# A change to a kernel

A Trainium2 kernel in Tile for eight cores. Each change is traced through the code before it is run; then its result is given, and at the end why.

## The reference

~~~python
import math
import jax, jax.numpy as jnp
from jax import lax
import numpy as np
D_MODEL = 1024
BATCH = 1
SEQ = 1024
DEPTH = 1
CHUNK = 64
D_MIX = D_MODEL
POOL_W = D_MIX // 2
POOL_WINDOWS = (2, 4, 8, 16)
N_POOL = len(POOL_WINDOWS)
POOL_GROUP = POOL_W // N_POOL
ATT_W = D_MIX - POOL_W
N_HEADS = 8
HEAD_DIM = ATT_W // N_HEADS
LEFT_CHUNKS = 8
BAND = (LEFT_CHUNKS + 1) * CHUNK
MAX_REL = 128
N_REL = 2 * MAX_REL + 1
D_FF = 2816
CONV_K = 3
PLE_DIM = 256
IN_COLS = POOL_W + 3 * ATT_W
EPS = 1e-6
kernel_name = "hybrid_pool_chunkattn_convffn_ple"
def rmsnorm(x, g):
    xf = x.astype(jnp.float32)
    y = xf * lax.rsqrt(jnp.mean(xf * xf, axis=-1, keepdims=True) + EPS)
    return (y * g.astype(jnp.float32)).astype(x.dtype)
def pool_mixer(u, w, b, scale):
    B, S, _ = u.shape
    ug = u.reshape(B, S, N_POOL, POOL_GROUP).astype(jnp.float32)
    cs = jnp.cumsum(ug, axis=1)
    cs = jnp.concatenate([jnp.zeros_like(cs[:, :1]), cs], axis=1)
    t = jnp.arange(S)
    pooled = []
    for gi, win in enumerate(POOL_WINDOWS):
        start = jnp.maximum(t + 1 - win, 0)
        cnt = (t + 1 - start).astype(jnp.float32)
        s = cs[:, t + 1, gi] - cs[:, start, gi]
        pooled.append(s / cnt[None, :, None])
    y = (jnp.stack(pooled, axis=2) - ug).astype(u.dtype)
    y = jnp.einsum('bsgc,gcd->bsgd', y, w) + b.reshape(N_POOL, POOL_GROUP)
    return y.reshape(B, S, POOL_W) * scale
def _rel_index():
    i = np.arange(CHUNK)[:, None]
    j = np.arange(BAND)[None, :]
    dist = i + LEFT_CHUNKS * CHUNK - j
    return (np.clip(dist, -MAX_REL, MAX_REL) + MAX_REL).astype(np.int32)
def chunk_attention(q, k, v, rel_bias):
    B, S, H, Dh = q.shape
    nc = S // CHUNK
    pad = LEFT_CHUNKS * CHUNK
    kp = jnp.pad(k, ((0, 0), (pad, 0), (0, 0), (0, 0)))
    vp = jnp.pad(v, ((0, 0), (pad, 0), (0, 0), (0, 0)))
    bias = rel_bias.astype(jnp.float32)[:, _rel_index()]
    qc = q.reshape(B, nc, CHUNK, H, Dh).transpose(1, 0, 2, 3, 4)
    scale = 1.0 / math.sqrt(Dh)
    band_pos = jnp.arange(BAND)
    def one_chunk(args):
        c, qb = args
        kb = lax.dynamic_slice_in_dim(kp, c * CHUNK, BAND, axis=1)
        vb = lax.dynamic_slice_in_dim(vp, c * CHUNK, BAND, axis=1)
        s = jnp.einsum('bqhd,bkhd->bhqk', qb, kb).astype(jnp.float32) * scale + bias
        valid = band_pos + c * CHUNK >= pad
        s = jnp.where(valid[None, None, None, :], s, -jnp.inf)
        pr = jax.nn.softmax(s, axis=-1).astype(vb.dtype)
        return jnp.einsum('bhqk,bkhd->bqhd', pr, vb)
    out = lax.map(one_chunk, (jnp.arange(nc), qc))
    return out.transpose(1, 0, 2, 3, 4).reshape(B, S, H * Dh)
def causal_dwconv(h, w, b):
    S = h.shape[1]
    hp = jnp.pad(h, ((0, 0), (CONV_K - 1, 0), (0, 0)))
    y = hp[:, 0:S] * w[0]
    for kk in range(1, CONV_K):
        y = y + hp[:, kk:kk + S] * w[kk]
    return y + b
def setup_float32(seed: int = 0) -> dict:
    key = jax.random.key(0)
    ks = jax.random.split(key, 20)
    f32 = jnp.float32
    nrm = lambda k, shape, s: (jax.random.normal(k, shape, f32) * s).astype(f32)
    return {
        "x": nrm(ks[0], (BATCH, SEQ, D_MODEL), 1.0),
        "p": nrm(ks[1], (DEPTH, BATCH, SEQ, PLE_DIM), 1.0),
        "norm_mix_g": 1.0 + nrm(ks[2], (DEPTH, D_MODEL), 0.02),
        "w_in": nrm(ks[3], (DEPTH, D_MODEL, IN_COLS), D_MODEL ** -0.5),
        "pool_w": nrm(ks[4], (DEPTH, N_POOL, POOL_GROUP, POOL_GROUP), POOL_GROUP ** -0.5),
        "pool_b": nrm(ks[5], (DEPTH, POOL_W), 0.01),
        "pool_scale": 1.0 + nrm(ks[6], (DEPTH, POOL_W), 0.1),
        "rel_bias": nrm(ks[7], (DEPTH, N_HEADS, N_REL), 0.5),
        "w_out": nrm(ks[8], (DEPTH, D_MIX, D_MODEL), 0.5 * D_MIX ** -0.5),
        "norm_ffn_g": 1.0 + nrm(ks[9], (DEPTH, D_MODEL), 0.02),
        "w_up": nrm(ks[10], (DEPTH, D_MODEL, 2 * D_FF), D_MODEL ** -0.5),
        "conv_w": nrm(ks[11], (DEPTH, CONV_K, D_FF), CONV_K ** -0.5),
        "conv_b": nrm(ks[12], (DEPTH, D_FF), 0.01),
        "w_down": nrm(ks[13], (DEPTH, D_FF, D_MODEL), 0.5 * D_FF ** -0.5),
        "norm_ple_g": 1.0 + nrm(ks[14], (DEPTH, D_MODEL), 0.02),
        "w_ple_gate": nrm(ks[15], (DEPTH, D_MODEL, D_MODEL), D_MODEL ** -0.5),
        "b_ple_gate": nrm(ks[16], (DEPTH, D_MODEL), 0.01),
        "w_ple": nrm(ks[17], (DEPTH, PLE_DIM, D_MODEL), 0.5 * PLE_DIM ** -0.5),
        "final_g": 1.0 + nrm(ks[18], (D_MODEL,), 0.02),
    }
def reference_float32(x, p, norm_mix_g, w_in, pool_w, pool_b, pool_scale, rel_bias, w_out,
              norm_ffn_g, w_up, conv_w, conv_b, w_down, norm_ple_g, w_ple_gate,
              b_ple_gate, w_ple, final_g):
    B, S, _ = x.shape
    h = x
    for i in range(DEPTH):
        hn = rmsnorm(h, norm_mix_g[i])
        z = hn @ w_in[i]
        u = z[..., :POOL_W]
        q, k, v = jnp.split(z[..., POOL_W:], 3, axis=-1)
        q = q.reshape(B, S, N_HEADS, HEAD_DIM)
        k = k.reshape(B, S, N_HEADS, HEAD_DIM)
        v = v.reshape(B, S, N_HEADS, HEAD_DIM)
        a = pool_mixer(u, pool_w[i], pool_b[i], pool_scale[i])
        o = chunk_attention(q, k, v, rel_bias[i])
        h = h + jnp.concatenate([a, o], axis=-1) @ w_out[i]
        hn = rmsnorm(h, norm_ffn_g[i])
        up = hn @ w_up[i]
        gt, val = up[..., :D_FF], up[..., D_FF:]
        gt = causal_dwconv(gt, conv_w[i], conv_b[i])
        h = h + (jax.nn.gelu(gt, approximate=False) * val) @ w_down[i]
        hn = rmsnorm(h, norm_ple_g[i])
        gate = jax.nn.sigmoid(hn @ w_ple_gate[i] + b_ple_gate[i])
        h = h + gate * (p[i] @ w_ple[i])
    return rmsnorm(h, final_g)
_drawn_inputs = setup_float32
def setup_float32(seed=0):
    import zlib
    import numpy as np
    out = dict(_drawn_inputs(seed))
    spreads = {}
    factors = {'norm_mix_g': 8.0,
     'pool_b': 42.288,
     'rel_bias': 3.711,
     'norm_ffn_g': 6.795,
     'conv_b': 39.396,
     'norm_ple_g': 64.0,
     'b_ple_gate': 64.0,
     'final_g': 8.423,
     'p': 2.801,
     'w_ple_gate': 4.211,
     'w_ple': 2.81}
    for name, (base, spread) in spreads.items():
        noise = np.random.default_rng([zlib.crc32(name.encode()), seed]).standard_normal(out[name].shape)
        drawn = base * np.exp(spread * noise) if base else spread * noise
        out[name] = __import__('jax').numpy.asarray(drawn.astype(out[name].dtype))
    for name, factor in factors.items():
        out[name] = (out[name] * factor).astype(out[name].dtype)
    return out
def setup_inputs():
    return {k: jnp.asarray(v).astype(jnp.bfloat16) for k, v in setup_float32(0).items()}
def reference(**inputs):
    out = reference_float32(**{k: v.astype(jnp.float32) for k, v in inputs.items()})
    return jax.tree.map(lambda v: v.astype(jnp.bfloat16), out)
~~~

## The kernel

This version passes the check below.

~~~python
import numpy as np
import ml_dtypes
import concourse.bass as bass
import concourse.tile as tile
from concourse import mybir
BF = mybir.dt.bfloat16
FP = mybir.dt.float16
F32 = mybir.dt.float32
I32 = mybir.dt.int32
ACT = mybir.ActivationFunctionType
ALU = mybir.AluOpType
AX = mybir.AxisListType
EPS = 1e-6
SYNC = mybir.DependencyInfo(mybir.DependencyClass.Sync, mybir.DependencyReason.DATA)
NEG = -1e30
WINDOWS = (2, 4, 8, 16)
def input_shard_spec():
    c8 = ("core_a", "core_b", "hbm")
    return {
        "rel_bias": (None, c8, None),
        "conv_w": (None, None, c8),
        "conv_b": (None, c8),
    }
def _pool_tables():
    tab = np.zeros((8, 128, 3, 128), np.float32)
    tp = np.arange(128)[:, None]
    t = np.arange(128)[None, :]
    for r in range(8):
        win = WINDOWS[r // 2]
        inside = (tp <= t) & (tp > t - win)
        eye = (tp == t).astype(np.float32)
        tab[r, :, 0] = inside / win - eye
        tab[r, :, 1] = ((tp - 128) > t - win) / win
        tab[r, :, 2] = inside / np.minimum(t + 1, win) - eye
    return tab.reshape(8, 128, 384).astype(ml_dtypes.bfloat16)
def _consts():
    c = np.zeros((128, 3, 128), np.float32)
    c[:, 0] = np.eye(128)
    c[:, 1] = np.eye(128)[::-1]
    c[:, 2] = 1.0
    return c.reshape(128, 384).astype(ml_dtypes.bfloat16)
def _aug():
    a = np.zeros((4, 1024), np.float32)
    half = (np.arange(1024) % 128) >= 64
    a[0] = 1.0
    a[1] = np.where(half, -60000.0, 0.0)
    a[2] = 1.0
    a[3] = np.where(half, 0.0, 60000.0)
    return a.astype(np.float16)
def kernel(tc, ins, outs):
    nc = tc.nc
    out = outs[0]
    tab_d = nc.inline_tensor(_pool_tables(), name="pool_tab")
    const_d = nc.inline_tensor(_consts(), name="const_tab")
    aug_d = nc.inline_tensor(_aug(), name="aug_tab")
    ext_d = nc.dram_tensor("ext_bias", [1, 512], BF)
    pid = nc.sync.partition_id()
    me = bass.ds(pid, 1)
    pid2 = nc.scalar.partition_id()
    DMA = nc.sync.dma_start
    DMA2 = nc.scalar.dma_start
    DMA3 = nc.gpsimd.dma_start
    with (
        tc.sbuf_pool(name="sb", bufs=1) as sb,
        tc.sbuf_pool(name="w2", bufs=2) as w2,
        tc.psum_pool(name="pp", bufs=1) as pp,
    ):
        n_ps = [0]
        def ps(shape, dt=F32):
            n_ps[0] += 1
            return pp.tile(shape, dt, name=f"ps{n_ps[0]}", tag="ps", bufs=4)
        def psS(shape, dt=F32):
            n_ps[0] += 1
            return pp.tile(shape, dt, name=f"psS{n_ps[0]}", tag="S", bufs=2)
        big = sb.tile([128, 8192], BF, name="big")
        bigxv = big[:].bitcast(FP).rearrange("p (h k r i) -> p h k r i", h=2, r=8, k=8)
        bigv = big[:].rearrange("p (h k r i) -> p h k r i", h=2, r=8, k=8)
        xnTo = sb.tile([128, 2, 8, 64], FP, name="xnTo")
        msend = [sb.tile([128, 8, 64], BF, name=f"msend{h}") for h in range(2)]
        mrecv = [sb.tile([128, 8, 64], BF, name=f"mrecv{h}") for h in range(2)]
        hn = [sb.tile([128, 8, 64], BF, name=f"hn{h}") for h in range(2)]
        gsend = [[sb.tile([128, 8, 64], BF, name=f"gsend{h}{j}") for j in range(3)] for h in range(2)]
        grecv = [[sb.tile([128, 8, 64], BF, name=f"grecv{h}{j}") for j in range(3)] for h in range(2)]
        otok = sb.tile([128, 1024], BF, name="otok")
        FN = (128, 128, 96)
        shared = [big[:]] + [m[:] for m in mrecv] + [g[:] for hh in grecv for g in hh]
        with (
            tc.collective(replica_groups=[list(range(8))], shared_outs=shared, sems=20) as cc,
            tc.manual_schedule(),
        ):
            sems = list(cc.sems)
            si = 0
            def after(dma, ins):
                tc.add_manual_dep(dma.ins, ins.ins.name, SYNC, reason="load_order")
                return dma
            def send_all(dst, src, pat):
                nonlocal si
                n = cc.remote_dma_broadcast_einops(dst, src, remote_sem=sems[si], repeat=pat)
                cc.wait_inc(sems[si], n, acquire=[dst])
                si += 1
            def a2a(dst, src):
                nonlocal si
                n = cc.remote_dma_broadcast_einops(dst, src, remote_sem=sems[si], rearrange="R p S i -> S p R i")
                cc.wait_inc(sems[si], n, acquire=[dst])
                si += 1
            def rsqrt(dst, src, x, t):
                nc.vector.tensor_scalar(x, src, 1.0 / 1024, EPS, ALU.mult, ALU.add)
                nc.vector.tensor_scalar(dst.bitcast(I32), x.bitcast(I32), -0.5, float(0x5F3759DF), ALU.mult, ALU.add)
                for _ in range(2):
                    nc.vector.scalar_tensor_tensor(t, dst, -0.5, dst, ALU.mult, ALU.mult)
                    nc.vector.tensor_tensor(t, t, x, ALU.mult)
                    nc.vector.scalar_tensor_tensor(dst, t, 1.5, dst, ALU.add, ALU.mult)
            C3 = 0.375**0.5
            def rsqrt3(dst, src, x, t):
                nc.vector.tensor_scalar(x, src, 1.0 / 1024, EPS, ALU.mult, ALU.add)
                nc.vector.tensor_scalar(dst.bitcast(I32), x.bitcast(I32), -0.5, float(0x5F3759DF), ALU.mult, ALU.add)
                nc.vector.scalar_tensor_tensor(t, dst, C3, dst, ALU.mult, ALU.mult)
                nc.vector.tensor_tensor(t, t, x, ALU.mult)
                nc.vector.scalar_tensor_tensor(t, t, -10.0 / 3.0 * C3, t, ALU.add, ALU.mult)
                nc.vector.scalar_tensor_tensor(dst, t, 1.875, dst, ALU.add, ALU.mult)
            def bc(col, n=64):
                return col.unsqueeze(2).to_broadcast([128, col.shape[-1], n])
            warm = sb.tile([128, 2], F32, name="warm")
            nc.vector.memset(warm[:], 0.0)
            wz = w2.tile([128, 640], BF, name="wz", tag="PT")
            nc.vector.memset(wz[:], 0.0)
            nc.scalar.activation(warm[:, 0:1], warm[:, 1:2], ACT.Exp)
            def warm_pe(n):
                z = ps([128, 512])
                for _ in range(n):
                    nc.tensor.matmul(z[:], lhsT=wz[:, 0:128], rhs=wz[:, 0:512], start=True, stop=True)
            cst = sb.tile([128, 384], BF, name="cst")
            DMA2(cst[:], const_d[:])
            ident, anti, ones = cst[:, 0:128], cst[:, 128:256], cst[:, 256:384]
            x_own = sb.tile([128, 1024], BF, name="x_own")
            xv = ins["x"][0].rearrange("(h r t) d -> h r t d", h=2, r=8)
            DMA(x_own[0:64, :], xv[0, me].rearrange("o t d -> (o t) d"))
            DMA2(x_own[64:128, :], xv[1, bass.ds(pid2, 1)].rearrange("o t d -> (o t) d"))
            prm = sb.tile([8, 128], BF, name="prm")
            DMA2(prm[:], ins["norm_mix_g"].rearrange("o (k c) -> (o k) c", c=128))
            prmb = sb.tile([8, 128], BF, name="prmb")
            DMA2(prmb[0:4, :], ins["pool_b"].rearrange("o (k c) -> (o k) c", c=128))
            DMA2(prmb[4:8, :], ins["pool_scale"].rearrange("o (k c) -> (o k) c", c=128))
            DMA2(ext_d[0:1, 0:128], ins["rel_bias"][0, :, 129:257])
            rb = ins["rel_bias"][0, :, 256:257]
            DMA2(ext_d[0:1, 128:256].unsqueeze(2), bass.AP(tensor=rb.tensor, offset=rb.offset, ap=[[1, 1], [0, 128], [1, 1]]))
            prmc = sb.tile([32, 128], BF, name="prmc")
            cvr = sb.tile([4, 352], BF, name="cvr")
            wqk = sb.tile([128, 8, 128], BF, name="wqk")
            wvu = sb.tile([128, 8, 128], BF, name="wvu")
            wi = ins["w_in"][0].rearrange("(k p) c -> p k c", p=128)
            def load_in(dst, base, eng=DMA, p=pid):
                return eng(dst, wi[:, :, bass.ds(p * 64 + base, 64)])
            load_in(wqk[:, :, 0:64], 512)
            pw = sb.tile([128, 4, 128], BF, name="pw")
            DMA(pw[:], ins["pool_w"][0].rearrange("g c d -> c g d"))
            woa = sb.tile([128, 4, 1024], BF, name="woa", tag="w8a")
            wov = ins["w_out"][0, 0:512].rearrange("(g p) d -> p g d", p=128)
            DMA(woa[:, 0:2], wov[:, 0:2])
            DMA(woa[:, 2:4], wov[:, 2:4])
            load_in(wqk[:, :, 64:128], 1024)
            ltab = sb.tile([128, 3, 128], BF, name="ltab")
            H = sb.tile([128, 2, 128], BF, name="H")
            hsrc = ext_d[0:1, 0:256]
            DMA(H[:, 0, :], bass.AP(tensor=hsrc.tensor, offset=0, ap=[[1, 128], [1, 128]]))
            rsrc = ins["rel_bias"][0, :, 1:2]
            DMA(H[:, 1, :], bass.AP(tensor=rsrc.tensor, offset=rsrc.offset, ap=[[1, 128], [1, 128]]))
            QT = sb.tile([128, 1024], FP, name="QT")
            KTn = sb.tile([128, 1024], FP, name="KTn")
            KTf = sb.tile([128, 1024], FP, name="KTf", tag="ktf")
            sc = sb.tile([128, 1], BF, name="sc")
            gts = sb.tile([128, 3, 1032], BF, name="gts")
            nc.gpsimd.memset(sc[:], 1.0)
            nc.gpsimd.memset(QT[64:128, :], 0.0)
            nc.gpsimd.memset(KTf[64:128, :], 0.0)
            DMA3(QT[64:66, :], aug_d[0:2, :])
            DMA3(KTf[64:66, :], aug_d[2:4, :])
            DMA3(sc[64:65, 0:1], ins["rel_bias"][0, :, 256:257])
            nc.gpsimd.memset(KTn[64:128, :], 0.0)
            nc.gpsimd.memset(gts[:, :, 0:8], 0.0)
            warm_pe(12)
            sqx = w2.tile([128, 1024], BF, name="sqx", tag="ct")
            ss = sb.tile([128, 2], F32, name="ss")
            nc.scalar.activation(sqx[:, 0:512], x_own[:, 0:512], ACT.Square, accum_out=ss[:, 0:1])
            nc.vector.scalar_tensor_tensor(sqx[:, 512:1024], x_own[:, 512:1024], 1.0, x_own[:, 512:1024], ALU.mult, ALU.mult, accum_out=ss[:, 1:2])
            rst1 = sb.tile([128, 1], F32, name="rst1")
            rsx1 = sb.tile([128, 1], F32, name="rsx1")
            rstd1 = sb.tile([128, 1], F32, name="rstd1")
            rstt1 = sb.tile([128, 1], F32, name="rstt1")
            nc.vector.tensor_tensor(rst1[:], ss[:, 0:1], ss[:, 1:2], ALU.add)
            identf = sb.tile([128, 128], FP, name="identf")
            nc.vector.tensor_copy(identf[:], ident)
            rsqrt(rstd1[:], rst1[:], rsx1[:], rstt1[:])
            xT = psS([128, 8, 128], BF)
            for k in range(8):
                nc.tensor.transpose(xT[:, k, :], x_own[:, 128 * k : 128 * k + 128], ident)
            prmT = sb.tile([128, 64], F32, name="prmT")
            tpg = ps([128, 64], BF)
            nc.tensor.transpose(tpg[:, 0:8], prm[:], ident[0:8, 0:8])
            nc.scalar.copy(prmT[:, 0:8], tpg[:, 0:8])
            gmix, pb, psc = prmT[:, 0:8], prmT[:, 8:12], prmT[:, 12:16]
            gffn, gple, gfin = prmT[:, 16:24], prmT[:, 24:32], prmT[:, 32:40]
            tpp = ps([128, 4, 128], BF)
            for g in range(4):
                nc.tensor.transpose(tpp[:, g, :], pw[:, g, :], ident)
            warm_pe(2)
            xn = sb.tile([128, 1024], FP, name="xn")
            tx = []
            for q in range(2):
                if q == 0:
                    nc.vector.tensor_scalar(xn[:, 0:512], x_own[:, 0:512], rstd1[:, 0:1], None, ALU.mult)
                else:
                    nc.scalar.activation(xn[:, 512:1024], x_own[:, 512:1024], ACT.Copy, scale=rstd1[:, 0:1])
                tp = ps([128, 4, 128], FP)
                tx.append(tp)
                for k in range(4):
                    nc.tensor.transpose(tp[:, k, :], xn[:, 128 * (4 * q + k) : 128 * (4 * q + k) + 128], identf[:])
            def gather_xn(h):
                ws = []
                for q in range(2):
                    ws += [0]
                    ws[q] = nc.vector.tensor_tensor(xnTo[:, h, 4 * q : 4 * q + 4, :], tx[q][:, :, 64 * h : 64 * h + 64], bc(gmix[:, 4 * q : 4 * q + 4]), ALU.mult)
                send_all(bigxv[:, h], xnTo[:, h], "R p k i -> S p k R i")
                return ws[h]
            tpq = psS([128, 64], BF)
            nc.tensor.transpose(tpq[:, 0:8], prmb[:], ident[0:8, 0:8])
            nc.scalar.copy(prmT[:, 8:16], tpq[:, 0:8])
            w = gather_xn(0)
            after(load_in(wvu[:, :, 0:64], 0), w)
            after(load_in(wvu[:, :, 64:128], 1536, DMA2, pid2), w)
            DMA(ltab[:].rearrange("p a b -> p (a b)"), tab_d[me].rearrange("o p f -> (o p) f"))
            bs = sb.tile([128, 4], BF, name="bs")
            nc.vector.tensor_tensor(bs[:], pb, psc, ALU.mult)
            pwT = sb.tile([128, 4, 128], BF, name="pwT")
            nc.vector.tensor_tensor(pwT[:], tpp[:], bc(psc, 128), ALU.mult)
            w = gather_xn(1)
            wtmp = sb.tile([128, 4, 1024], BF, name="wtmp", tag="w8b")
            Wc = sb.tile([128, 8, 1024], BF, name="Wc")
            after(DMA(Wc[64:128], ins["w_out"][0, 512:1024].rearrange("(r p) d -> p r d", p=64)), w)
            Wcv = Wc[:].rearrange("p (g s) d -> p g s d", s=2)
            for g in range(4):
                for e in range(2):
                    pm = ps([128, 512])
                    nc.tensor.matmul(pm[:], lhsT=pwT[:, g, :], rhs=woa[:, g, 512 * e : 512 * e + 512], start=True, stop=True)
                    if e == 0:
                        nc.scalar.copy(wtmp[:, g, 0:512], pm[:])
                    else:
                        nc.vector.tensor_copy(wtmp[:, g, 512:1024], pm[:])
            pc = ps([128, 8])
            for o in range(8):
                for g in range(4):
                    nc.tensor.matmul(pc[:, o : o + 1], lhsT=woa[:, g, 128 * o : 128 * o + 128], rhs=bs[:, g : g + 1], start=(g == 0), stop=(g == 3))
            cbias = sb.tile([128, 8], F32, name="cbias")
            nc.vector.tensor_copy(cbias[:], pc[:])
            DMA(Wcv[0:64, :, 0, :], wtmp[0:64])
            DMA(Wcv[0:64, :, 1, :], wtmp[64:128])
            nc.gpsimd.memset(H[0:64, 1, 0:64], NEG)
            nc.vector.tensor_scalar(QT[64:66, :], QT[64:66, :], sc[64:66, 0:1], None, ALU.mult)
            xTc = sb.tile([128, 2, 8, 64], F32, name="xTc")
            for h in range(2):
                nc.vector.tensor_tensor(xTc[:, h], xT[:, :, 64 * h : 64 * h + 64], bc(cbias[:]), ALU.add)
            vu = sb.tile([128, 8, 128], BF, name="vu")
            def project_qk(h):
                pq = ps([128, 512])
                for k in range(8):
                    nc.tensor.matmul(pq[:], lhsT=wqk[:, k, :], rhs=bigxv[:, h, k], start=(k == 0), stop=(k == 7))
                cols = slice(512 * h, 512 * h + 512)
                nc.vector.tensor_scalar(QT[0:64, cols], pq[0:64, :], 0.125, None, ALU.mult)
                nc.scalar.copy(KTn[0:64, cols], pq[64:128, :])
                nc.gpsimd.tensor_copy(KTf[0:64, cols], KTn[0:64, cols])
            def project_vu(h):
                pvu = ps([128, 4, 128])
                for t in range(4):
                    for k in range(8):
                        nc.tensor.matmul(pvu[:, t, :], lhsT=bigxv[:, h, k, 2 * t : 2 * t + 2, :].rearrange("p r i -> p (r i)"), rhs=wvu[:, k, :], start=(k == 0), stop=(k == 7))
                nc.vector.tensor_copy(vu[:, 4 * h : 4 * h + 4, :], pvu[:])
            st = [dict() for _ in range(8)]
            def scores(t):
                b0 = max(0, 4 - t)
                q = slice(128 * t, 128 * t + 128)
                S = psS([128, 1024])
                st[t].update(S=S, b0=b0, n=640 - 128 * b0)
                for b in range(b0, 5):
                    kb = t - 4 + b
                    ks = slice(128 * kb, 128 * kb + 128)
                    o = S[:, 128 * b : 128 * b + 128]
                    if b == 0:
                        nc.tensor.matmul(o, lhsT=QT[:, q], rhs=KTf[:, ks], start=True, stop=True)
                    elif b < 3:
                        nc.tensor.matmul(o, lhsT=QT[0:65, q], rhs=KTf[0:65, ks], start=True, stop=True)
                    else:
                        nc.tensor.matmul(o, lhsT=QT[:, q], rhs=KTn[:, ks], start=True, stop=False)
                        nc.tensor.matmul(o, lhsT=H[:, b - 3, :], rhs=anti, start=False, stop=True)
            def soft_exp(t):
                d = st[t]
                Sv = d["S"][:, 128 * d["b0"] : 640]
                nm = w2.tile([128, 1], F32, name="nm", tag="nm", bufs=3)
                nc.vector.tensor_reduce(nm[:], Sv, AX.X, ALU.max, negate=True)
                d["P"] = w2.tile([128, 640], BF, name="P", tag="P", bufs=3)
                d["sm"] = w2.tile([128, 1], F32, name="sm", tag="sm", bufs=3)
                nc.scalar.activation(d["P"][:, : d["n"]], Sv, ACT.Exp, bias=nm[:, 0:1], accum_out=d["sm"][:, 0:1])
            def soft_norm(t):
                d = st[t]
                rs = w2.tile([128, 1], F32, name="rs", tag="rs")
                nc.vector.reciprocal(rs[:], d["sm"][:])
                nc.vector.tensor_scalar(d["P"][:, : d["n"]], d["P"][:, : d["n"]], rs[:, 0:1], None, ALU.mult)
            def flip(t):
                d = st[t]
                n = d["n"]
                pt = ps([128, 640], BF)
                PT = w2.tile([128, 640], BF, name="PT", tag="PT")
                d["PT"] = PT
                for b in range(n // 128):
                    nc.tensor.transpose(pt[:, 128 * b : 128 * b + 128], d["P"][:, 128 * b : 128 * b + 128], ident)
                d["cp"] = (pt, PT, n)
            def flip_copy(t):
                pt, PT, n = st[t]["cp"]
                if t % 2 == 0 or t == 7:
                    nc.scalar.copy(PT[:, :n], pt[:, :n])
                else:
                    nc.vector.tensor_copy(PT[:, :n], pt[:, :n])
            def values(t):
                d = st[t]
                nb = d["n"] // 128
                po = ps([128, 128])
                d["po"] = po
                nc.tensor.matmul(po[0:64, :], lhsT=vu[:, t, 0:64], rhs=ltab[:, 2 if t == 0 else 0, :], start=True, stop=(t == 0))
                if t > 0:
                    nc.tensor.matmul(po[0:64, :], lhsT=vu[:, t - 1, 0:64], rhs=ltab[:, 1, :], start=False, stop=True)
                for b in range(nb):
                    nc.tensor.matmul(po[64:128, :], lhsT=vu[:, t - nb + 1 + b, 64:128], rhs=d["PT"][:, 128 * b : 128 * b + 128], start=(b == 0), stop=(b == nb - 1))
            def values_out(t):
                h, tt = divmod(t, 4)
                return nc.vector.tensor_copy(msend[h][:, 2 * tt : 2 * tt + 2, :].rearrange("p s i -> p (s i)"), st[t]["po"][:])
            mx = [dict(), dict()]
            def mix_mm(h, os):
                if "pm" not in mx[h]:
                    mx[h]["pm"] = ps([128, 8, 64])
                pm = mx[h]["pm"]
                for o in os:
                    for r in range(8):
                        nc.tensor.matmul(pm[:, o, :], lhsT=Wc[:, r, 128 * o : 128 * o + 128], rhs=mrecv[h][:, r, :], start=(r == 0), stop=(r == 7))
            def mix_a(h):
                hr = sb.tile([128, 8, 64], F32, name=f"hr{h}")
                mx[h]["hr"] = hr
                nc.vector.tensor_tensor(hr[:], mx[h]["pm"][:], xTc[:, h], ALU.add)
                sq = w2.tile([128, 8, 64], BF, name="sq", tag="sq")
                mx[h]["sq"] = sq
                nc.scalar.activation(sq[:], hr[:], ACT.Square)
                hg = w2.tile([128, 8, 64], F32, name="hg", tag="th", bufs=1)
                mx[h]["hg"] = hg
                nc.vector.tensor_tensor(hg[:], hr[:], bc(gffn), ALU.mult)
            def mix_b(h):
                pn = ps([128, 64])
                for k in range(8):
                    nc.tensor.matmul(pn[:], lhsT=ones, rhs=mx[h]["sq"][:, k, :], start=(k == 0), stop=(k == 7))
                x = w2.tile([128, 64], F32, name="rsx", tag="rsx")
                t = w2.tile([128, 64], F32, name="rst", tag="rst")
                rstd = w2.tile([128, 64], F32, name="rstd", tag="rstd")
                rsqrt3(rstd[:], pn[:], x[:], t[:])
                nc.vector.tensor_tensor(hn[h][:], mx[h]["hg"][:], rstd[:].unsqueeze(1).to_broadcast([128, 8, 64]), ALU.mult)
                send_all(bigv[:, h], hn[h][:], "R p k i -> S p k R i")
            wple = sb.tile([128, 2, 1024], BF, name="wple")
            p_own = sb.tile([128, 256], BF, name="p_own")
            pT = sb.tile([128, 2, 128], BF, name="pT")
            pl = sb.tile([128, 2, 8, 64], F32, name="pl")
            def ple_t():
                tp = ps([128, 2, 128], BF)
                for k in range(2):
                    nc.tensor.transpose(tp[:, k, :], p_own[:, 128 * k : 128 * k + 128], ident)
                nc.vector.tensor_copy(pT[:], tp[:])
            def ple_mm(h):
                pm = ps([128, 8, 64])
                for o in range(8):
                    for k in range(2):
                        nc.tensor.matmul(pm[:, o, :], lhsT=wple[:, k, 128 * o : 128 * o + 128], rhs=pT[:, k, 64 * h : 64 * h + 64], start=(k == 0), stop=(k == 1))
                nc.scalar.mul(pl[:, h], pm[:], 0.5)
            wg = sb.tile([128, 8, 352], BF, name="wg")
            wv = sb.tile([128, 8, 352], BF, name="wv")
            wu = ins["w_up"][0].rearrange("(k p) f -> p k f", p=128)
            wd = sb.tile([128, 8, 3, 1024], BF, name="wd")
            wds = ins["w_down"][0].rearrange("(r f) d -> f r d", r=8)
            wpg = [None, None]
            pv = ins["p"][0, 0].rearrange("(h r t) d -> h r t d", h=2, r=8)
            def load_up():
                for h in range(2):
                    DMA(p_own[64 * h : 64 * h + 64, :], pv[h, me].rearrange("o t d -> (o t) d"))
                DMA(wple[:], ins["w_ple"][0].rearrange("(k p) d -> p k d", p=128))
                DMA(wg[:], wu[:, :, bass.ds(pid * 352, 352)])
                DMA(wv[:], wu[:, :, bass.ds(pid * 352 + 2816, 352)])
            def load_wd(i, ins_):
                j, rr = divmod(i, 2)
                after(DMA(wd[0 : FN[j], 4 * rr : 4 * rr + 4, j, :], wds[128 * j : 128 * j + FN[j], 4 * rr : 4 * rr + 4, :]), ins_)
            def load_gate(i, ins_):
                wpg[i] = sb.tile([128, 4, 1024], BF, name=f"wpg{i}", tag=("w8a", "w8b")[i])
                after(DMA(wpg[i][:], ins["w_ple_gate"][0, 512 * i : 512 * i + 512].rearrange("(k p) d -> p k d", p=128)), ins_)
            project_qk(0)
            scores(0)
            project_vu(0)
            scores(1)
            soft_exp(0)
            soft_exp(1)
            scores(2)
            soft_norm(0)
            tpr = ps([128, 64], BF)
            cvT = sb.tile([128, 3, 4], F32, name="cvT")
            tpc = ps([128, 3, 4], BF)
            load_up()
            for i, n in enumerate(["norm_ffn_g", "norm_ple_g"]):
                DMA2(prmc[8 * i : 8 * i + 8, :], ins[n].rearrange("o (k c) -> (o k) c", c=128))
            DMA2(prmc[16:24, :], ins["final_g"].rearrange("(k c) -> k c", c=128))
            DMA2(cvr[0:3, :], ins["conv_w"][0])
            DMA2(cvr[3:4, :], ins["conv_b"][:])
            dg = sb.tile([128, 8, 128], BF, name="dg")
            for i in range(8):
                flip(i)
                if i == 0:
                    project_qk(1)
                if i + 2 < 8:
                    soft_exp(i + 2)
                if i + 1 < 8:
                    soft_norm(i + 1)
                if i + 3 < 8:
                    scores(i + 3)
                flip_copy(i)
                if i == 1:
                    project_vu(1)
                if i > 0:
                    values(i - 1)
                    values_out(i - 1)
                    if i == 4:
                        a2a(mrecv[0][:], msend[0][:])
                if i == 3:
                    nc.tensor.transpose(tpr[:, 0:24], prmc[0:24, :], ident[0:24, 0:24])
                    nc.vector.tensor_copy(prmT[:, 16:40], tpr[:, 0:24])
                    for j in range(3):
                        nc.tensor.transpose(tpc[0 : FN[j], j, :], cvr[0:4, 128 * j : 128 * j + FN[j]], ident[0:4, 0:4])
                    nc.vector.tensor_copy(cvT[:, 0:2], tpc[:, 0:2])
                    nc.vector.tensor_copy(cvT[0:96, 2], tpc[0:96, 2])
                if i == 4:
                    ple_t()
                if i == 5:
                    mix_mm(0, range(8))
                if i == 6:
                    mix_a(0)
            values(7)
            values_out(7)
            a2a(mrecv[1][:], msend[1][:])
            mix_b(0)
            nc.scalar.activation(warm[:, 0:1], warm[:, 1:2], ACT.Gelu)
            ple_mm(0)
            ple_mm(1)
            mix_mm(1, range(8))
            mix_a(1)
            mix_b(1)
            nc.gpsimd.tensor_tensor(dg[:], ident.unsqueeze(1).to_broadcast([128, 8, 128]), bc(gfin, 128), ALU.mult)
            def up(h, j):
                f = FN[j]
                pu = psS([128, 2, 512])
                for e, w in enumerate((wg, wv)):
                    for k in range(8):
                        nc.tensor.matmul(pu[0:f, e, :], lhsT=w[:, k, 128 * j : 128 * j + f], rhs=bigv[:, h, k], start=(k == 0), stop=(k == 7))
                o = 8 + 512 * h
                ev = nc.scalar.copy(gts[0:f, j, o : o + 512], pu[0:f, 0, :])
                ct = w2.tile([128, 512], F32, name="ct", tag="ct")
                nc.scalar.activation(ct[0:f], pu[0:f, 0, :], ACT.Identity, bias=cvT[0:f, j, 3:4], scale=cvT[0:f, j, 2:3])
                nc.vector.scalar_tensor_tensor(ct[0:f], gts[0:f, j, o - 1 : o + 511], cvT[0:f, j, 1:2], ct[0:f], ALU.mult, ALU.add)
                nc.vector.scalar_tensor_tensor(ct[0:f], gts[0:f, j, o - 2 : o + 510], cvT[0:f, j, 0:1], ct[0:f], ALU.mult, ALU.add)
                ge = w2.tile([128, 512], F32, name="ge", tag="ge")
                nc.scalar.activation(ge[0:f], ct[0:f], ACT.Gelu)
                nc.vector.tensor_tensor(gsend[h][j][0:f].rearrange("p s i -> p (s i)"), ge[0:f], pu[0:f, 1, :], ALU.mult)
                a2a(grecv[h][j][0:f], gsend[h][j][0:f])
                return ev
            bgz = None
            for h in range(2):
                for j in range(3):
                    ev = up(h, j)
                    i = 3 * h + j
                    if i == 0:
                        load_wd(0, ev)
                        load_wd(1, ev)
                        load_wd(2, ev)
                        bgz = sb.tile([128, 1024], BF, name="bgz", tag="ktf")
                        nc.gpsimd.memset(bgz[:], 0.0)
                    elif i < 4:
                        load_wd(i + 2, ev)
                        if i == 1:
                            DMA(bgz[0:1, :], ins["b_ple_gate"][:])
                    else:
                        load_gate(i - 4, ev)
            dn = [dict(), dict()]
            def down_mm(h, j, os):
                if "pd" not in dn[h]:
                    dn[h]["pd"] = ps([128, 8, 64])
                pd = dn[h]["pd"]
                f = FN[j]
                for o in os:
                    for r in range(8):
                        nc.tensor.matmul(
                            pd[:, o, :],
                            lhsT=wd[0:f, r, j, 128 * o : 128 * o + 128],
                            rhs=grecv[h][j][0:f, r, :],
                            start=(j == 0 and o == 0 and r == 0),
                            stop=(j == 2 and o == 7 and r == 7),
                            skip_group_check=True,
                        )
            HALF = (slice(0, 4), slice(4, 8))
            def down_out(h):
                h2 = sb.tile([128, 8, 64], F32, name=f"h2{h}")
                sq = w2.tile([128, 8, 64], BF, name="sq", tag="sq")
                hp = w2.tile([128, 8, 64], BF, name="hp", tag="hp")
                dn[h].update(h2=h2, sq=sq, hp=hp)
                for c in HALF:
                    nc.vector.tensor_tensor(h2[:, c], dn[h]["pd"][:, c], mx[h]["hr"][:, c], ALU.add)
                    nc.scalar.activation(sq[:, c], h2[:, c], ACT.Square)
                for c in HALF:
                    nc.vector.tensor_tensor(hp[:, c], h2[:, c], bc(gple[:, c]), ALU.mult)
            def down_norm(h):
                pn = ps([128, 64])
                for k in range(8):
                    nc.tensor.matmul(pn[:], lhsT=ones, rhs=dn[h]["sq"][:, k, :], start=(k == 0), stop=(k == 7))
                x = w2.tile([128, 64], F32, name="rsx", tag="rsx")
                t = w2.tile([128, 64], F32, name="rst", tag="rst")
                rstd = w2.tile([128, 64], F32, name="rstd", tag="rstd")
                rsqrt3(rstd[:], pn[:], x[:], t[:])
                sd = w2.tile([128, 64], BF, name="sd", tag="sd")
                nc.vector.tensor_tensor(sd[:], x[:], rstd[:], ALU.mult)
                dn[h].update(rstd=rstd, sd=sd)
            def gate_mm(h, kh, oh):
                if "pg" not in dn[h]:
                    dn[h]["pg"] = [ps([128, 4, 64]) for _ in range(2)]
                pg = dn[h]["pg"][oh]
                for o in range(4):
                    for k in range(4):
                        oc = 128 * (4 * oh + o)
                        nc.tensor.matmul(pg[:, o, :], lhsT=wpg[kh][:, k, oc : oc + 128], rhs=dn[h]["hp"][:, 4 * kh + k, :], start=(kh == 0 and o == 0 and k == 0), stop=False, skip_group_check=True)
            def gate_bias(h, oh):
                for o in range(4):
                    oc = 128 * (4 * oh + o)
                    nc.tensor.matmul(dn[h]["pg"][oh][:, o, :], lhsT=bgz[:, oc : oc + 128], rhs=dn[h]["sd"][:], start=False, stop=(o == 3), skip_group_check=True)
            def gate_elem(h):
                d = dn[h]
                z = w2.tile([128, 8, 64], F32, name="th", tag="th", bufs=1)
                hb = w2.tile([128, 8, 64], BF, name="hb", tag="hb")
                sq = w2.tile([128, 8, 64], BF, name="sq", tag="sq")
                d.update(hb=hb, sqf=sq)
                for oh, c in enumerate(HALF):
                    nc.vector.tensor_tensor(z[:, c], d["pg"][oh][:], d["rstd"][:].unsqueeze(1).to_broadcast([128, 4, 64]), ALU.mult)
                    nc.scalar.activation(z[:, c], z[:, c], ACT.Tanh, scale=0.5)
                for oh, c in enumerate(HALF):
                    nc.vector.scalar_tensor_tensor(z[:, c], z[:, c], 1.0, pl[:, h, c], ALU.add, ALU.mult)
                    nc.vector.tensor_tensor(hb[:, c], d["h2"][:, c], z[:, c], ALU.add)
                    nc.scalar.activation(sq[:, c], hb[:, c], ACT.Square)
            def gate_fin(h, pieces):
                d = dn[h]
                sl = slice(64 * h, 64 * h + 64)
                pn = ps([128, 1])
                po = [ps([128, 512]) for _ in range(2)]
                for k in range(8):
                    nc.tensor.matmul(po[k // 4][sl, 128 * (k % 4) : 128 * (k % 4) + 128], lhsT=d["hb"][:, k, :], rhs=dg[:, k, :], start=True, stop=True)
                for k in range(8):
                    nc.tensor.matmul(pn[sl, :], lhsT=d["sqf"][:, k, :], rhs=ones[:, 0:1], start=(k == 0), stop=(k == 7))
                rf = sb.tile([128, 1], F32, name=f"rf{h}")
                xs = sb.tile([128, 1], F32, name=f"xs{h}")
                ts_ = sb.tile([128, 1], F32, name=f"ts{h}")
                rsqrt3(rf[sl], pn[sl, :], xs[sl], ts_[sl])
                nc.scalar.activation(otok[sl, 0:512], po[0][sl, :], ACT.Copy, scale=rf[sl, 0:1])
                if h == 0:
                    nc.scalar.activation(otok[sl, 512:1024], po[1][sl, :], ACT.Copy, scale=rf[sl, 0:1])
                else:
                    nc.vector.tensor_scalar(otok[sl, 512:1024], po[1][sl, :], rf[sl, 0:1], None, ALU.mult)
                fin = big[:].rearrange("p (r d) -> p r d", r=8)
                ov = out[0].rearrange("(h r t) d -> h t r d", h=2, r=8)
                w = 1024 // pieces
                for c in range(pieces):
                    cs = slice(w * c, w * c + w)
                    send_all(fin[sl, :, cs], otok[sl, cs], "R p d -> S p R d")
                for c in range(pieces):
                    cs = slice(w * c, w * c + w)
                    DMA(ov[h][:, :, cs], fin[sl, :, cs])
            O8 = range(8)
            for j in range(3):
                down_mm(0, j, O8)
            down_out(0)
            down_mm(1, 0, O8)
            down_norm(0)
            for kh in range(2):
                for oh in range(2):
                    gate_mm(0, kh, oh)
            gate_bias(0, 0)
            gate_bias(0, 1)
            gate_elem(0)
            down_mm(1, 1, O8)
            down_mm(1, 2, range(3))
            gate_fin(0, 1)
            down_mm(1, 2, range(3, 8))
            down_out(1)
            gate_mm(1, 0, 0)
            down_norm(1)
            gate_mm(1, 0, 1)
            gate_mm(1, 1, 0)
            gate_bias(1, 0)
            gate_mm(1, 1, 1)
            gate_bias(1, 1)
            gate_elem(1)
            gate_fin(1, 4)
~~~

## The check

Each version is built for the chip and then run in the instruction-level simulator with its race detector on. The run must end, and the outputs must be finite and agree with the reference within bounds. A version can fail by a data race, a semaphore race, a deadlock, NaN or inf, wrong values, a read of memory that it has not written, or a refusal by the build. The simulator fills memory that was never written with NaN and refuses most reads of bytes that still belong to an earlier tile. Tile gives a tile its slot at its first write; tiles of one tag take their slots in the order in which the code first writes them, while other ready work may be reordered; a deadlock over slots is found when the kernel is built. The race detector takes semaphore waits and drains, with what follows from them, as order. Queue order serves between TensorE's matmuls and transposes, except in the row-tile case below; on another engine it does not order a compute instruction's write after an earlier compute instruction's read, whatever the distance. It also counts as data races, when nothing orders them, two engines on one PSUM bank and 32-partition quadrant, reads included; two matmuls from different row tiles of one tiling mode into one bank and quadrant; and two Pool instructions in which different Q7 cores both read or both write the same 16 partitions, the cores being counted from each operand's start partition. A wait on an engine's compute instruction covers its earlier compute instructions. Most reads of SBUF or PSUM bytes last written under another tensor's name are refused, padding included.

## Change 1, to the kernel above

~~~diff
--- before.py
+++ after.py
@@ -139,11 +139,6 @@
             prm = sb.tile([8, 128], BF, name="prm")
             DMA2(prm[:], ins["norm_mix_g"].rearrange("o (k c) -> (o k) c", c=128))
             prmb = sb.tile([8, 128], BF, name="prmb")
-            DMA2(prmb[0:4, :], ins["pool_b"].rearrange("o (k c) -> (o k) c", c=128))
-            DMA2(prmb[4:8, :], ins["pool_scale"].rearrange("o (k c) -> (o k) c", c=128))
-            DMA2(ext_d[0:1, 0:128], ins["rel_bias"][0, :, 129:257])
-            rb = ins["rel_bias"][0, :, 256:257]
-            DMA2(ext_d[0:1, 128:256].unsqueeze(2), bass.AP(tensor=rb.tensor, offset=rb.offset, ap=[[1, 1], [0, 128], [1, 1]]))
             prmc = sb.tile([32, 128], BF, name="prmc")
             cvr = sb.tile([4, 352], BF, name="cvr")
             wqk = sb.tile([128, 8, 128], BF, name="wqk")
@@ -162,9 +157,7 @@
             ltab = sb.tile([128, 3, 128], BF, name="ltab")
             H = sb.tile([128, 2, 128], BF, name="H")
             hsrc = ext_d[0:1, 0:256]
-            DMA(H[:, 0, :], bass.AP(tensor=hsrc.tensor, offset=0, ap=[[1, 128], [1, 128]]))
             rsrc = ins["rel_bias"][0, :, 1:2]
-            DMA(H[:, 1, :], bass.AP(tensor=rsrc.tensor, offset=rsrc.offset, ap=[[1, 128], [1, 128]]))
             QT = sb.tile([128, 1024], FP, name="QT")
             KTn = sb.tile([128, 1024], FP, name="KTn")
             KTf = sb.tile([128, 1024], FP, name="KTf", tag="ktf")
@@ -178,11 +171,19 @@
             DMA3(sc[64:65, 0:1], ins["rel_bias"][0, :, 256:257])
             nc.gpsimd.memset(KTn[64:128, :], 0.0)
             nc.gpsimd.memset(gts[:, :, 0:8], 0.0)
+            nc.gpsimd.tensor_scalar(QT[64:66, :], QT[64:66, :], sc[64:66, 0:1], None, ALU.mult)
             warm_pe(12)
             sqx = w2.tile([128, 1024], BF, name="sqx", tag="ct")
             ss = sb.tile([128, 2], F32, name="ss")
             nc.scalar.activation(sqx[:, 0:512], x_own[:, 0:512], ACT.Square, accum_out=ss[:, 0:1])
             nc.vector.scalar_tensor_tensor(sqx[:, 512:1024], x_own[:, 512:1024], 1.0, x_own[:, 512:1024], ALU.mult, ALU.mult, accum_out=ss[:, 1:2])
+            DMA2(ext_d[0:1, 0:128], ins["rel_bias"][0, :, 129:257])
+            rb = ins["rel_bias"][0, :, 256:257]
+            DMA2(ext_d[0:1, 128:256].unsqueeze(2), bass.AP(tensor=rb.tensor, offset=rb.offset, ap=[[1, 1], [0, 128], [1, 1]]))
+            DMA2(prmb[0:4, :], ins["pool_b"].rearrange("o (k c) -> (o k) c", c=128))
+            DMA2(prmb[4:8, :], ins["pool_scale"].rearrange("o (k c) -> (o k) c", c=128))
+            DMA(H[:, 0, :], bass.AP(tensor=hsrc.tensor, offset=0, ap=[[1, 128], [1, 128]]))
+            DMA2(H[:, 1, :], bass.AP(tensor=rsrc.tensor, offset=rsrc.offset, ap=[[1, 128], [1, 128]]))
             rst1 = sb.tile([128, 1], F32, name="rst1")
             rsx1 = sb.tile([128, 1], F32, name="rsx1")
             rstd1 = sb.tile([128, 1], F32, name="rstd1")
@@ -191,7 +192,7 @@
             identf = sb.tile([128, 128], FP, name="identf")
             nc.vector.tensor_copy(identf[:], ident)
             rsqrt(rstd1[:], rst1[:], rsx1[:], rstt1[:])
-            xT = psS([128, 8, 128], BF)
+            xT = ps([128, 8, 128], BF)
             for k in range(8):
                 nc.tensor.transpose(xT[:, k, :], x_own[:, 128 * k : 128 * k + 128], ident)
             prmT = sb.tile([128, 64], F32, name="prmT")
@@ -200,7 +201,7 @@
             nc.scalar.copy(prmT[:, 0:8], tpg[:, 0:8])
             gmix, pb, psc = prmT[:, 0:8], prmT[:, 8:12], prmT[:, 12:16]
             gffn, gple, gfin = prmT[:, 16:24], prmT[:, 24:32], prmT[:, 32:40]
-            tpp = ps([128, 4, 128], BF)
+            tpp = psS([128, 4, 128], BF)
             for g in range(4):
                 nc.tensor.transpose(tpp[:, g, :], pw[:, g, :], ident)
             warm_pe(2)
@@ -246,33 +247,37 @@
                         nc.scalar.copy(wtmp[:, g, 0:512], pm[:])
                     else:
                         nc.vector.tensor_copy(wtmp[:, g, 512:1024], pm[:])
-            pc = ps([128, 8])
-            for o in range(8):
-                for g in range(4):
-                    nc.tensor.matmul(pc[:, o : o + 1], lhsT=woa[:, g, 128 * o : 128 * o + 128], rhs=bs[:, g : g + 1], start=(g == 0), stop=(g == 3))
-            cbias = sb.tile([128, 8], F32, name="cbias")
-            nc.vector.tensor_copy(cbias[:], pc[:])
             DMA(Wcv[0:64, :, 0, :], wtmp[0:64])
             DMA(Wcv[0:64, :, 1, :], wtmp[64:128])
             nc.gpsimd.memset(H[0:64, 1, 0:64], NEG)
-            nc.vector.tensor_scalar(QT[64:66, :], QT[64:66, :], sc[64:66, 0:1], None, ALU.mult)
             xTc = sb.tile([128, 2, 8, 64], F32, name="xTc")
-            for h in range(2):
+            cbias = sb.tile([128, 8], F32, name="cbias")
+            def bias_mm():
+                pc = ps([128, 8])
+                for o in range(8):
+                    for g in range(4):
+                        nc.tensor.matmul(pc[:, o : o + 1], lhsT=woa[:, g, 128 * o : 128 * o + 128], rhs=bs[:, g : g + 1], start=(g == 0), stop=(g == 3))
+                nc.vector.tensor_copy(cbias[:], pc[:])
+            def residual(h):
                 nc.vector.tensor_tensor(xTc[:, h], xT[:, :, 64 * h : 64 * h + 64], bc(cbias[:]), ALU.add)
             vu = sb.tile([128, 8, 128], BF, name="vu")
-            def project_qk(h):
+            def qk_mm(h):
                 pq = ps([128, 512])
                 for k in range(8):
                     nc.tensor.matmul(pq[:], lhsT=wqk[:, k, :], rhs=bigxv[:, h, k], start=(k == 0), stop=(k == 7))
+                return pq
+            def qk_out(h, pq):
                 cols = slice(512 * h, 512 * h + 512)
                 nc.vector.tensor_scalar(QT[0:64, cols], pq[0:64, :], 0.125, None, ALU.mult)
                 nc.scalar.copy(KTn[0:64, cols], pq[64:128, :])
                 nc.gpsimd.tensor_copy(KTf[0:64, cols], KTn[0:64, cols])
-            def project_vu(h):
+            def vu_mm(h):
                 pvu = ps([128, 4, 128])
                 for t in range(4):
                     for k in range(8):
                         nc.tensor.matmul(pvu[:, t, :], lhsT=bigxv[:, h, k, 2 * t : 2 * t + 2, :].rearrange("p r i -> p (r i)"), rhs=wvu[:, k, :], start=(k == 0), stop=(k == 7))
+                return pvu
+            def vu_out(h, pvu):
                 nc.vector.tensor_copy(vu[:, 4 * h : 4 * h + 4, :], pvu[:])
             st = [dict() for _ in range(8)]
             def scores(t):
@@ -340,7 +345,7 @@
                 for o in os:
                     for r in range(8):
                         nc.tensor.matmul(pm[:, o, :], lhsT=Wc[:, r, 128 * o : 128 * o + 128], rhs=mrecv[h][:, r, :], start=(r == 0), stop=(r == 7))
-            def mix_a(h):
+            def mix_res(h):
                 hr = sb.tile([128, 8, 64], F32, name=f"hr{h}")
                 mx[h]["hr"] = hr
                 nc.vector.tensor_tensor(hr[:], mx[h]["pm"][:], xTc[:, h], ALU.add)
@@ -349,15 +354,17 @@
                 nc.scalar.activation(sq[:], hr[:], ACT.Square)
                 hg = w2.tile([128, 8, 64], F32, name="hg", tag="th", bufs=1)
                 mx[h]["hg"] = hg
-                nc.vector.tensor_tensor(hg[:], hr[:], bc(gffn), ALU.mult)
-            def mix_b(h):
+                nc.gpsimd.tensor_tensor(hg[:], hr[:], bc(gffn), ALU.mult)
+            def mix_sum(h):
                 pn = ps([128, 64])
+                mx[h]["pn"] = pn
                 for k in range(8):
                     nc.tensor.matmul(pn[:], lhsT=ones, rhs=mx[h]["sq"][:, k, :], start=(k == 0), stop=(k == 7))
+            def mix_norm(h):
                 x = w2.tile([128, 64], F32, name="rsx", tag="rsx")
                 t = w2.tile([128, 64], F32, name="rst", tag="rst")
                 rstd = w2.tile([128, 64], F32, name="rstd", tag="rstd")
-                rsqrt3(rstd[:], pn[:], x[:], t[:])
+                rsqrt3(rstd[:], mx[h]["pn"][:], x[:], t[:])
                 nc.vector.tensor_tensor(hn[h][:], mx[h]["hg"][:], rstd[:].unsqueeze(1).to_broadcast([128, 8, 64]), ALU.mult)
                 send_all(bigv[:, h], hn[h][:], "R p k i -> S p k R i")
             wple = sb.tile([128, 2, 1024], BF, name="wple")
@@ -394,28 +401,47 @@
             def load_gate(i, ins_):
                 wpg[i] = sb.tile([128, 4, 1024], BF, name=f"wpg{i}", tag=("w8a", "w8b")[i])
                 after(DMA(wpg[i][:], ins["w_ple_gate"][0, 512 * i : 512 * i + 512].rearrange("(k p) d -> p k d", p=128)), ins_)
-            project_qk(0)
+            q0 = qk_mm(0)
+            qk_out(0, q0)
+            bias_mm()
             scores(0)
-            project_vu(0)
             scores(1)
             soft_exp(0)
             soft_exp(1)
+            v0 = vu_mm(0)
+            residual(0)
+            soft_norm(0)
+            vu_out(0, v0)
+            soft_norm(1)
             scores(2)
-            soft_norm(0)
-            tpr = ps([128, 64], BF)
-            cvT = sb.tile([128, 3, 4], F32, name="cvT")
-            tpc = ps([128, 3, 4], BF)
+            q1 = qk_mm(1)
+            soft_exp(2)
+            flip(0)
+            qk_out(1, q1)
+            flip_copy(0)
+            scores(3)
+            flip(1)
+            flip_copy(1)
+            soft_exp(3)
+            soft_norm(2)
+            v1 = vu_mm(1)
+            values(0)
+            vu_out(1, v1)
+            values_out(0)
+            residual(1)
+            scores(4)
             load_up()
             for i, n in enumerate(["norm_ffn_g", "norm_ple_g"]):
                 DMA2(prmc[8 * i : 8 * i + 8, :], ins[n].rearrange("o (k c) -> (o k) c", c=128))
             DMA2(prmc[16:24, :], ins["final_g"].rearrange("(k c) -> k c", c=128))
             DMA2(cvr[0:3, :], ins["conv_w"][0])
             DMA2(cvr[3:4, :], ins["conv_b"][:])
+            tpr = ps([128, 64], BF)
+            cvT = sb.tile([128, 3, 4], F32, name="cvT")
+            tpc = ps([128, 3, 4], BF)
             dg = sb.tile([128, 8, 128], BF, name="dg")
-            for i in range(8):
+            for i in range(2, 8):
                 flip(i)
-                if i == 0:
-                    project_qk(1)
                 if i + 2 < 8:
                     soft_exp(i + 2)
                 if i + 1 < 8:
@@ -423,13 +449,15 @@
                 if i + 3 < 8:
                     scores(i + 3)
                 flip_copy(i)
-                if i == 1:
-                    project_vu(1)
-                if i > 0:
-                    values(i - 1)
-                    values_out(i - 1)
-                    if i == 4:
-                        a2a(mrecv[0][:], msend[0][:])
+                values(i - 1)
+                if i == 6:
+                    mix_res(0)
+                if i == 7:
+                    mix_sum(0)
+                values_out(i - 1)
+                if i == 4:
+                    a2a(mrecv[0][:], msend[0][:])
+                    ple_t()
                 if i == 3:
                     nc.tensor.transpose(tpr[:, 0:24], prmc[0:24, :], ident[0:24, 0:24])
                     nc.vector.tensor_copy(prmT[:, 16:40], tpr[:, 0:24])
@@ -437,22 +465,19 @@
                         nc.tensor.transpose(tpc[0 : FN[j], j, :], cvr[0:4, 128 * j : 128 * j + FN[j]], ident[0:4, 0:4])
                     nc.vector.tensor_copy(cvT[:, 0:2], tpc[:, 0:2])
                     nc.vector.tensor_copy(cvT[0:96, 2], tpc[0:96, 2])
-                if i == 4:
-                    ple_t()
                 if i == 5:
                     mix_mm(0, range(8))
-                if i == 6:
-                    mix_a(0)
             values(7)
             values_out(7)
             a2a(mrecv[1][:], msend[1][:])
-            mix_b(0)
+            mix_norm(0)
             nc.scalar.activation(warm[:, 0:1], warm[:, 1:2], ACT.Gelu)
             ple_mm(0)
             ple_mm(1)
             mix_mm(1, range(8))
-            mix_a(1)
-            mix_b(1)
+            mix_res(1)
+            mix_sum(1)
+            mix_norm(1)
             nc.gpsimd.tensor_tensor(dg[:], ident.unsqueeze(1).to_broadcast([128, 8, 128]), bc(gfin, 128), ALU.mult)
             def up(h, j):
                 f = FN[j]
~~~

### Trace

1. The diff, in order:
   - The `prmb`, `ext_d` and two `H` loads leave the load block and come back after the squares. `H[:, 1, :]` goes from the sync queue to the scalar queue.
   - The scaling of `QT[64:66]` moves from Vector to Pool, early.
   - `xT` goes from tag S (2 slots of 2 banks) to tag ps (4 slots of 1 bank), and `tpp` goes from ps to S.
   - `pc`/`cbias` become `bias_mm`, and the `xTc` adds become `residual(h)`.
   - `project_qk` and `project_vu` split into mm and out halves.
   - `mix_a`/`mix_b` become `mix_res`, `mix_sum` and `mix_norm`, with `hg` now on Pool.
   - The prologue is unrolled through flips 0 and 1 and the loop runs 2..7. `ple_t` moves within i=4.

2. Moved loads: is anything read before its load? `prmb` is first read by the `tpq` transpose, still after both loads. `H` is first touched by `nc.gpsimd.memset(H[0:64, 1, 0:64], NEG)` and then by `scores`, both later in code than both loads. `H[:, 0, :]` reads `ext_d` 0..254; the two `ext_d` DMAs, covering 0..255, stand just above it in code. This is the same write-then-read pair on the same two queues. `hsrc` and `rsrc` are still defined earlier, and `rb` is defined before its use. The scalar queue holds these loads behind a Square that needs only `x_own`, so no wait runs backwards.

3. Pool scaling: `nc.gpsimd.tensor_scalar(QT[64:66, :], QT[64:66, :], sc[64:66, 0:1], ...)`. All operands are in SBUF and start at partition 64, so Pool's lack of a PSUM port does not matter. The Trainium skill describes per-partition scalars of any 1/2/4-byte dtype for Vector; for Pool it does not say, so some refusal risk stays.
   - Writers: `QT[64:66]` by memset then DMA3; `sc[64]` by memset then DMA3; `sc[65]` by memset only.
   - Cores: the `QT` memset starts at 64, so core 0 writes 64–79, and the new instruction writes 64–65 from core 0 as well. `memset(sc[:])` starts at 0, so core 4 wrote `sc[64:80]`, while core 0 now reads `sc[64:66]`. The Trainium skill states that consecutive Pool instructions are no barrier between cores, so is there a wait? `DMA3(sc[64:65, 0:1], ...)` overwrites bytes of that memset and so waits for its completion. The scaling reads the DMA's bytes and so waits for the DMA. The chain covers row 65 too, since the memset as a whole was awaited.
   - Value: row 64 becomes 1.0·bias and row 65 stays -60000, as before. The old Vector line is gone, so nothing is scaled twice. `scores(0)` reads the rows later, by a tracked dependency.

4. `xT` in ps: shape [128,8,128] bf16 is 2048 bytes, exactly one bank. It is held until `residual(1)`, so three slots serve everything else. Run by hand:
   - z(12) 0, `xT` 1, `tpg` 2, z(2) 3, then `tx[0]` and `tx[1]` take slots freed by z and `tpg`. Both `tx` are freed by the `gather_xn` multiplies, with no ps tile first written between. Held: three of four.
   - The eight `pm` are each freed by their own copy.
   - q0 is freed by `qk_out(0)`, `pc` by the `cbias` copy, and v0 by `vu_out(0)`, with only `residual(0)` and Vector softmax work between.
   - q1 and pt0 are live beside `xT`: three. Both are freed by `qk_out(1)` and `flip_copy(0)`.
   - pt1 is freed by `flip_copy(1)`. v1 and po0 beside `xT`: three, freed by `vu_out(1)` and `values_out(0)`. Then `residual(1)` frees `xT`.

   No release needs a later first write, so there is no cycle.

5. Tag S: `tpp` and `tpq` take the two slots. `pwT` frees the first, the `prmT[:, 8:16]` copy the second, both before `scores(0)`. S2 needs `soft_exp(0)`, S3 `soft_exp(1)`, S4 `soft_exp(2)`: each stands earlier. In the loop at i=2, `scores(5)` needs `soft_exp(3)`, issued in the prologue; at i=4, `scores(7)` needs `soft_exp(5)`, issued at i=3.

6. Other tags: P has 3 slots. P3 needs `flip(0)`, P4 at i=2 needs `flip(1)`; both are earlier. PT has 2 slots with `wz` in one: PT0 takes the free one, PT1 takes `wz`'s after the warm matmuls, PT2 needs `values(0)`, done in the prologue. PT3 at i=3 needs `values(1)`, issued at i=2. `sm` and `nm` keep depth 3, since `soft_norm` trails by at most two.

7. Are data ready in the new order? `scores(3)` touches chunks 0..3, all in half 0. `scores(4)` needs half 1 of QT and KTn, written by `qk_out(1)`. `flip(1)` follows `soft_norm(1)`, `flip(2)` follows `soft_norm(2)`, and at i=2 `soft_norm(3)` follows `soft_exp(3)`. `values(0)` needs `vu[:, 0]` from `vu_out(0)`; `values(4)` at i=5 needs `vu_out(1)`. Each of flips, norms, values 0..7 occurs once: values 0 in the prologue, 1..6 in the loop, 7 after.

8. Residual: `bias_mm` writes `cbias` before `residual(0)`, with `bs` and `woa` already loaded. Both `xTc` halves are ready before `mix_res(0)` at i=6. `woa`'s last read moves to `bias_mm`, well before `load_gate(0)` reuses its slot.

9. Mix: `hg` on Pool reads `hr` and `gffn`, both SBUF fp32; `gffn` is copied at i=3. The operands start at partition 0, so cores match for both halves. `th` has one slot: `mix_norm(0)` frees hg0 before `mix_res(1)` writes hg1. ps at i=6: pm, pt6, po5. At i=7 and after: pn beside pt7, po6, po7, four at most, with pt7 and po6 freed by their copies. pn waits for `mix_norm(0)`, behind `values_out(7)`, which needs only po7, so four slots suffice. `mix_sum(0)` on TensorE needs `sq`, from a Square issued at i=6.

10. Remote traffic: could `hn[0]` land in a peer's `big` half 0 while it is still read? A sender needs `mrecv[0]` from all peers; each peer sends after `values_out(3)`, which follows `values(3)` on TensorE, after `qk_mm(0)` and `vu_mm(0)`. Matmuls complete in program order. Half 1 is covered likewise through `mrecv[1]`. The order and number of sends are unchanged, so the semaphore indices hold at 17 of 20.

11. Slots, operands and remote reuse all close. The riskiest new access is Pool's read of `sc[64:66]`, closed by `DMA3(sc[64:65, 0:1], ...)` standing between memset and use. What is left is possible refusal of a bf16 pointer scalar on Pool. The forecast is a pass.

Verdict before the run: it passes the check (chance of passing: 83 in 100).

### Result

The version passed the check.

## Why change 1 passed

A near version produced NaN or inf:

~~~text
concourse.bass_interp.WorkerFailure: Worker process crashed during simulation: 1 (exit code 1), 2 (exit code 1), 3 (exit code 1), 4 (exit code 1), 5 (exit code 1), 6 (exit code 1), 7 (exit code 1), 8 (exit code 1)
Worker 1 raised bass_rust.NonfiniteError: ext_bias has 16384 nan elements, 100%
(The other workers' errors are in this exception's `raised`, and on stderr.)
~~~

From that version to this one:

~~~diff
--- before.py
+++ after.py
@@ -158,5 +158,4 @@
             H = sb.tile([128, 2, 128], BF, name="H")
             hsrc = ext_d[0:1, 0:256]
-            DMA(H[:, 0, :], bass.AP(tensor=hsrc.tensor, offset=0, ap=[[1, 128], [1, 128]]))
             rsrc = ins["rel_bias"][0, :, 1:2]
             QT = sb.tile([128, 1024], FP, name="QT")
@@ -184,4 +183,5 @@
             DMA2(prmb[0:4, :], ins["pool_b"].rearrange("o (k c) -> (o k) c", c=128))
             DMA2(prmb[4:8, :], ins["pool_scale"].rearrange("o (k c) -> (o k) c", c=128))
+            DMA(H[:, 0, :], bass.AP(tensor=hsrc.tensor, offset=0, ap=[[1, 128], [1, 128]]))
             DMA2(H[:, 1, :], bass.AP(tensor=rsrc.tensor, offset=rsrc.offset, ap=[[1, 128], [1, 128]]))
             rst1 = sb.tile([128, 1], F32, name="rst1")
~~~

The change could most easily have broken at the moved bias loads. `ext_d` is a DRAM scratch tensor that the kernel fills itself with two `DMA2` copies and then reads through a hand-built pattern into `H[:, 0, :]`. In the passing version `DMA(H[:, 0, :], bass.AP(tensor=hsrc.tensor, offset=0, ap=[[1, 128], [1, 128]]))` stands below both writes. The read covers elements 0 to 254 and the writes cover 0 to 255, so every byte has a writer earlier in the code, and Tile, which tracks read-after-write in the order traced, makes the load wait although it is issued from another queue.

The near version moved the two `ext_d` writes below the squares but left that `DMA` up beside `hsrc`. Traced there, the read has no earlier writer, so nothing makes it wait for one. The message says `ext_bias has 16384 nan elements, 100%`: 16384 is 128 × 128, the whole read pattern, taken from memory still filled with NaN. The differing lines are exactly that one load in its two places. The rule comes from the code's order together with Tile's dependency tracking; the message confirms it.

On Pool, the scaling of `QT[64:66]` is ordered behind the `sc` memset through the DMA into `sc[64:65, 0:1]`.

The trace in hindsight. The forecast was right. Step 2 decided it: it names the two `ext_d` writes above the `H[:, 0, :]` load and the range 0..254 inside 0..255.

The counts in step 4 hold. The eight `pm` are each freed by their own copy, and "Held: three of four" for the `tx` stage is `xT` and the two `tx`, since `tpg` and both warm tiles are released by then. In step 9, "four at most" with pn, pt7, po6 and po7 also stands, `xT` being gone.

One detail in step 3 is wrong: "row 65 stays -60000" holds only for the second 64 of each 128 columns, since `_aug` puts 0 in the others; multiplying by 1.0 leaves both unchanged, so the step's conclusion stands. 

The result settles step 3's doubt: the build accepted a bf16 pointer scalar in a Pool `tensor_scalar`. How the chip treats it was not run.

To carry over. When loads are moved down past other work and one of them reads a DRAM scratch tensor that the kernel writes itself, check that every write of the bytes it reads still stands above it in the code, since Tile orders a read only behind writes already traced.
